# A change to a kernel

A Trainium2 kernel in raw Bass. Each change is traced through the code before it is run; then its result is given, and at the end why.

## The inputs

From the reference program:

~~~python
D_MODEL = 1024
BATCH = 1
SEQ = 512
DEPTH = 1
LRU_HEADS = 8
LRU_BLOCK = D_MODEL // 8
D_LRU = LRU_HEADS * LRU_BLOCK
CONV_GROUPS = 4
D_CONV = CONV_GROUPS * (D_MODEL // 8)
D_MIX = D_LRU + D_CONV
D_IN = 2 * D_LRU + 3 * D_CONV
IN_SPLITS = (D_LRU, 2 * D_LRU, 2 * D_LRU + D_CONV, 2 * D_LRU + 2 * D_CONV)
LRU_CONV_W = 4
LRU_PADS = ((LRU_CONV_W - 1, 0), (0, LRU_CONV_W - 1))
LRU_C = 8.0
SHORT_CONV_W = 3
PEER_HEADS = 8
PEER_QDIM = 256
PEER_HALF = PEER_QDIM // 2
N_KEYS = 128
N_EXPERTS = N_KEYS * N_KEYS
PEER_TOPK = 16
PEER_CHUNK = 128
LN_EPS = 1e-5
RMS_EPS = 1e-6
ALPHA = (2.0 * DEPTH) ** 0.25
BETA = (8.0 * DEPTH) ** -0.25
kernel_name = "hymba_griffin_shortconv_peer_encoder_block"
_drawn_inputs = setup_inputs
def setup_inputs(seed: int = 0) -> dict:
    key = jax.random.key(seed)
    ks = jax.random.split(key, 28)
    f32 = jnp.float32
    L = DEPTH
    def nrm(k, shape, scale):
        return jax.random.normal(k, shape, f32) * scale
    a0 = jax.random.uniform(ks[10], (L, 2, D_LRU), f32, minval=0.9, maxval=0.999)
    p = a0 ** (1.0 / LRU_C)
    lam = jnp.log(p) - jnp.log1p(-p)
    return {
        "x": nrm(ks[0], (BATCH, SEQ, D_MODEL), 1.0),
        "ln_emb_g": 1.0 + nrm(ks[1], (D_MODEL,), 0.02),
        "ln_emb_b": nrm(ks[2], (D_MODEL,), 0.02),
        "w_in": nrm(ks[3], (L, D_MODEL, D_IN), D_MODEL ** -0.5),
        "lru_conv_w": nrm(ks[4], (L, 2, LRU_CONV_W, D_LRU), LRU_CONV_W ** -0.5),
        "lru_conv_b": nrm(ks[5], (L, 2, D_LRU), 0.01),
        "lru_wa": nrm(ks[6], (L, 2, LRU_HEADS, LRU_BLOCK, LRU_BLOCK), LRU_BLOCK ** -0.5),
        "lru_ba": nrm(ks[7], (L, 2, D_LRU), 0.01),
        "lru_wx": nrm(ks[8], (L, 2, LRU_HEADS, LRU_BLOCK, LRU_BLOCK), LRU_BLOCK ** -0.5),
        "lru_bx": nrm(ks[9], (L, 2, D_LRU), 0.01),
        "lru_lambda": lam,
        "conv_w": nrm(ks[11], (L, SHORT_CONV_W, D_CONV), SHORT_CONV_W ** -0.5),
        "norm_lru_g": 1.0 + nrm(ks[12], (L, D_LRU), 0.02),
        "norm_conv_g": 1.0 + nrm(ks[13], (L, D_CONV), 0.02),
        "w_out": nrm(ks[14], (L, D_MIX, D_MODEL), BETA * D_MIX ** -0.5),
        "ln1_g": 1.0 + nrm(ks[15], (L, D_MODEL), 0.02),
        "ln1_b": nrm(ks[16], (L, D_MODEL), 0.02),
        "peer_wq": nrm(ks[17], (L, D_MODEL, PEER_HEADS * PEER_QDIM), D_MODEL ** -0.5),
        "peer_k1": nrm(ks[18], (L, N_KEYS, PEER_HALF), PEER_HALF ** -0.5),
        "peer_k2": nrm(ks[19], (L, N_KEYS, PEER_HALF), PEER_HALF ** -0.5),
        "peer_u": nrm(ks[20], (L, N_EXPERTS, D_MODEL), D_MODEL ** -0.5),
        "peer_v": nrm(ks[21], (L, N_EXPERTS, D_MODEL), BETA),
        "ln2_g": 1.0 + nrm(ks[22], (L, D_MODEL), 0.02),
        "ln2_b": nrm(ks[23], (L, D_MODEL), 0.02),
    }
def setup_inputs(seed=0):
    import zlib
    import numpy as np
    out = dict(_drawn_inputs(seed))
    spreads = {}
    factors = {'lru_ba': 20.279, 'lru_bx': 6.741, 'norm_conv_g': 2.694, 'ln2_g': 7.967, 'ln2_b': 8.217}
    for name, (base, spread) in spreads.items():
        noise = np.random.default_rng([zlib.crc32(name.encode()), seed]).standard_normal(out[name].shape)
        drawn = base * np.exp(spread * noise) if base else spread * noise
        out[name] = __import__('jax').numpy.asarray(drawn.astype(out[name].dtype))
    for name, factor in factors.items():
        out[name] = (out[name] * factor).astype(out[name].dtype)
    return out
~~~

## The kernel

This version passes the check below. Parts that the changes do not touch are left out, as marked.

~~~python
from contextlib import ExitStack
from dataclasses import dataclass
from typing import Callable
import numpy as np
import concourse.bass as bass
from concourse import mybir
F32 = mybir.dt.float32
F32R = mybir.dt.float32r
BF16 = mybir.dt.bfloat16
U32 = mybir.dt.uint32
I32 = mybir.dt.int32
ALU = mybir.AluOpType
ACT = mybir.ActivationFunctionType
AX = mybir.AxisListType
P = 128
T, D = 512, 1024
TB, KD = T // P, D // P
HALF_D = D // 2
# ... lines 19 to 23 left out
QH, TOPK = 8, 16
WIDE = NARROW = 4
CANDS = WIDE * TOPK + (TOPK - WIDE) * NARROW
KEYS = 128
SLOTS = QH * TOPK
# ... lines 29 to 31 left out
DT = TB - 1
DTOK = DT * P
QC = 2 * QH
QUERIES_LAST = 3
BY_QUERIES = QC + QUERIES_LAST
MADE = 96
RING = 3
EARLY_HEADS = 4
GELS = 4
ST = DT - 1
NT, HALF = 4, P // 2
PAIRS = KEYS // 2
# ... lines 44 to 46 left out
SELECT_AT = {ST: (0, 0, 0, 0, 1, 1, 1, 1), DT: (2, 2, 3, 3, 4, 4, 5, 5), 0: tuple(range(7, 15)),
# ... lines 48 to 51 left out
def far_plan():
    done, plan = 0, [0]
    for m in range(MADE):
        s = m - BY_QUERIES
        if not (s < FIRST_GATHER + 2 or 28 <= s < 36 or 9 < s < 15 and s % 2):
            done += 2 if 15 < s < 28 and s % 3 == 0 and done % 2 or s == 72 else 1
        plan.append(done)
    return plan
def scatters(m):
    if m < QC - 3:
        return 0
    if m < QC or m >= BY_QUERIES + BY_POOL:
        return 1 if m >= QC and m % 6 == 0 else 2
    return 1
SCATTERED_BY = [min(SLOTS, sum(scatters(e) for e in range(m))) for m in range(MADE + 1)]
# ... lines 67 to 71 left out
class Chain:
    def __init__(self, eng, sem):
        self.eng, self.sem, self.n = eng, sem, 0
# ... lines 75 to 81 left out
def build(nc, a, out, gates_dram, act_dram):
    ctx = ExitStack()
    with ctx:
        sem = lambda name: ctx.enter_context(nc.semaphore(name))
        sb = lambda name, shape, dt=F32: ctx.enter_context(nc.sbuf_tensor(name, shape, dt))
        bank = [ctx.enter_context(nc.psum_tensor(f"bank{i}", [P, 512], F32)) for i in range(8)]
        h = sb("h", [P, TB, D])
        ident = sb("ident", [P, P])
        iota = sb("iota", [P, KEYS])
        small = sb("small", [P, 4])
# ... lines 92 to 103 stand in the diff
        feed = ExpertFeed(a, sem, feed_room, act_dram, gates_dram)
        with ExitStack() as rs:
            rb = lambda name, shape, dt=F32: rs.enter_context(nc.sbuf_tensor(name, shape, dt))
            top = rb("top", [P, TB, QH, TOPK])
            pos = rb("pos", [P, TB, QH, TOPK], U32)
            key = rb("key", [P, TB, QH, 2, TOPK], U32)
            cells.hold(rb)
            with ExitStack() as st:
                asked = queries(nc, a, sem, st, bank, h, ident, iota, pB, xhi, xlo, acts, act_dram, top, pos, key, mixed,
                                cells, feed_room, feed_parts)
            made = gates(nc, sem, bank, ident, iota, acts, far, act_dram, top, pos, key, gates_dram, shared, feed, cells,
                         asked)
        with ExitStack() as st:
                used = experts(nc, a, sem, st, bank, h, small, acts, far, act_dram, feed, cells, made, out)
                with nc.Block() as block:
                    @block.sync
                    def _(eng):
                        mixed.sync(eng)
# ... lines 122 to 125 left out
                    def _(eng):
                        mixed.tensor(eng)
# ... lines 128 to 131 left out
                    def _(eng):
                        mixed.scalar(eng)
# ... lines 134 to 137 left out
                    def _(eng):
                        mixed.vector(eng)
# ... lines 140 to 143 left out
                    def _(eng):
                        mixed.gpsimd(eng)
# ... lines 146 to 149 left out
class Programs:
# ... lines 151 to 157 left out
    out_used: Callable | None = None
    inverted: Callable | None = None
class GateCells:
    ROWS = 16
    ZEROED = KEYS // ROWS
    def __init__(self, nc, sem, sb, gates_dram):
        self.nc = nc
        self.matrix = gates_dram
        self.flat = gates_dram.rearrange("c j b a (t o) -> (c j b a t) o", o=1)
        self.zeros = sb("gate_zeros", [P, 2 * P])
        self.token = sb("token", [P, 1])
        self.zeroed, self.listed, self.token_ready = sem("gates_zeroed"), sem("cells_listed"), sem("token_ready")
        self.landed = [sem(f"gates_landed{i}") for i in range(2)]
    def hold(self, sb):
# ... lines 172 to 174 left out
        self.pair = sb("gate_row_pairs", [P, SLOTS], U32)
        self.within = sb("place_in_pair", [P, 2])
    def number_tokens(self, eng):
        self.nc.gpsimd.iota(self.token[:, :], [[0, 1]], base=ST * P, channel_multiplier=1,
                            allow_small_or_imprecise_dtypes=True).then_inc(self.token_ready, 1)
    def zero(self, eng, n):
        at, pairs = slice(n * self.ROWS // 2, (n + 1) * self.ROWS // 2), self.ROWS // 2
        eng.dma_start(self.matrix[at, :, 2 * ST:2 * ST + 2, :, :].rearrange("c j b a t -> j c (b a t)"),
                      self.zeros[:, :].unsqueeze(1).broadcast_to([P, pairs, 2 * P])).then_inc(self.zeroed, 16)
    def place_tokens(self, eng, link):
        V = self.nc.vector
        eng.wait_ge(self.token_ready, 1)
        link(V.tensor_scalar(out=self.within[:, 0:1], in0=self.token[:, :], scalar1=float(ST * P + HALF),
                             scalar2=float(HALF), op0=ALU.is_ge, op1=ALU.mult))
        link(V.scalar_tensor_tensor(out=self.within[:, 1:2], in0=self.token[:, :], scalar=float(ST * P),
                                    in1=self.within[:, 0:1], op0=ALU.add, op1=ALU.add))
    def list_cells(self, eng, link, sel, q, n):
        V, at, size = self.nc.vector, slice(q * TOPK, (q + n) * TOPK), n * TOPK
        i, j, half = sel[:, 0, 0:size], sel[:, 1, 0:size], float(HALF)
        link(V.tensor_scalar(out=self.at[:, at], in0=i, scalar1=1.0, scalar2=None, op0=ALU.mult))
        link(V.tensor_scalar(out=self.pair[:, at], in0=self.at[:, at].bitcast(U32), scalar1=1, scalar2=None,
                             op0=ALU.logical_shift_right))
        link(V.scalar_tensor_tensor(out=self.row[:, at], in0=j, scalar=2.0 * DTOK / half, in1=i, op0=ALU.mult, op1=ALU.add))
        link(V.scalar_tensor_tensor(out=self.row[:, at], in0=self.pair[:, at], scalar=2.0 * DTOK * P / half - 2.0,
# ... lines 199 to 202 left out
    def scatter(self, eng, k):
        q = k // TOPK
        if k == 0:
            eng.wait_ge(self.zeroed, 16 * self.ZEROED)
        if k in (0, EARLY_HEADS * TOPK):
            eng.wait_ge(self.listed, 1 + k // (EARLY_HEADS * TOPK))
        if k % TOPK == 0 and q > 0:
            eng.wait_ge(self.landed[(q - 1) % 2], 16 * TOPK * ((q - 1) // 2 + 1))
# ... lines 211 to 213 left out
    def wait_for_all(self, eng):
        for i in range(2):
            eng.wait_ge(self.landed[i], 16 * TOPK * (QH // 2))
class ByChannel:
    def __init__(self, nc, sem, name, h, bank, ident, gain, shift, whole, hi, lo):
        self.nc, self.h, self.bank, self.ident = nc, h, bank, ident
        self.gain, self.shift, self.whole, self.hi, self.lo = gain, shift, whole, hi, lo
        self.turned, self.whole_ready, self.hi_ready, self.ready = (sem(f"{name}_{n}") for n in (
            "turned", "whole_ready", "hi_ready", "split"))
    def turn(self, eng, tb, k):
        ins = self.nc.tensor.transpose(self.bank[k][:, tb * P:(tb + 1) * P], self.h[:, tb, k * P:(k + 1) * P],
                                       self.ident[:, :])
        if tb == TB - 1:
            ins.then_inc(self.turned, 1)
# ... lines 228 to 238 left out
def in_one_place(nc, sb, name, shape):
    with nc.sbuf_tensor(name, shape, F32) as whole:
        pass
    return whole, sb(f"{name}_parts", shape, F32R)
def mixer(nc, a, sem, st, bank, h, ident, ones, iota, small, pB, cells, acts):
    V, S, G = nc.vector, nc.scalar, nc.gpsimd
    sb = lambda name, shape, dt=F32: st.enter_context(nc.sbuf_tensor(name, shape, dt))
    NW = 3
    hT_hi, hT_lo = acts.xhi, acts.xlo
    wbuf = [raw.rearrange("p (k c) -> p k c", k=KD) for raw in acts.raw[:NW]]
    w_hi, w_lo = acts.hi, acts.lo
    head_raw, head_parts = in_one_place(nc, sb, "head_weights", [P, D])
    wg = head_raw.rearrange("p (g i d c) -> p g i d c", g=2, i=2, d=2)
    wg_flat = head_raw.rearrange("p (g w) -> p g w", g=2)
    y, y_parts = in_one_place(nc, sb, "y", [P, MIX, T])
    ln = sb("ln", [P, 2, D])
# ... lines 255 to 258 left out
    prods = sb("conv_products", [P, T + 2])
    xc = sb("xc", [P, 2, 2, T])
    th = sb("th", [P, 2, 2, T])
    da = sb("da", [P, 2, T])
    dw = sb("dw", [P, 2, T])
    dq = sb("dq", [P, 2, T])
    hd = sb("hd", [P, 2, T])
    sq = sb("sq", [P, 2, T])
    wo, wo_parts = in_one_place(nc, sb, "wo", [P, MIX, D])
    raw_parts = (*acts.raw_parts, head_parts)
    spare = sb("y_hi", [P, MIX - 2 * len(raw_parts), T - P], F32R)
    halves_of = lambda raw: [raw[:, i * (T - P):(i + 1) * (T - P)] for i in range(2)]
    y_hi = [part for raw in raw_parts for part in halves_of(raw)] + [spare[:, i, :] for i in range(MIX - 2 * len(raw_parts))]
    wo_hi = [acts.xhi.rearrange("p (c k) t -> p c (k t)", c=4)[:, c, :] for c in range(4)]
    wo_hi += [acts.xlo.rearrange("p (c k) t -> p c (k t)", c=4)[:, c, :] for c in range(4)]
    wo_hi += [part.rearrange("p k e -> p (k e)") for part in (*acts.hi, *acts.lo)]
    wo_lo = [wo_parts[:, c, :] for c in range(MIX)]
    y_lo = [y_parts[:, c, P:T] for c in range(MIX)]
# ... lines 277 to 280 left out
    turner = ByChannel(nc, sem, "hT", h, bank, ident, pB[:, PC_EMB_G:PC_EMB_G + KD],
                       pB[:, PC_EMB_B:PC_EMB_B + KD], dq, hT_hi, hT_lo)
# ... lines 283 to 310 left out
    n_act = lambda n: sum(not b for b in by_dve[:n + 1])
    n_dve = lambda n: sum(by_dve[:n + 1])
# ... lines 313 to 324 left out
    def sync(eng):
        for tb in range(TB):
            eng.dma_start(h[:, tb, :], a["x"][0, tb * P:(tb + 1) * P, :]).then_inc(x_loaded[tb], 16)
        for n, c in enumerate(order):
            after(eng, w_lo_ready, n - NW + 1)
            eng.dma_start(acts.raw[n % NW][:, :], a["w_in_chunks"][c]).then_inc(w_loaded[n % NW], 16)
# ... lines 331 to 339 left out
    def gpsimd(eng):
# ... lines 341 to 345 left out
        G.iota(iota[:, :], [[1, KEYS]], base=0, channel_multiplier=0,
# ... lines 347 to 389 left out
        eng.wait_ge(turner.turned, KD)
# ... lines 391 to 409 left out
    def scalar(eng):
# ... lines 411 to 421 left out
        for k in range(KD):
# ... lines 423 to 482 left out
        for i, c in enumerate(made):
            S.activation(wo_hi[c], wo[:, c, :], ACT.Copy).then_inc(wo_hi_ready, 1)
            eng.wait_ge(y_ready, i + 1)
            S.activation(y_hi[c], y[:, c, P:T], ACT.Copy).then_inc(y_hi_ready, 1)
    def vector(eng):
# ... lines 488 to 510 left out
        for k in range(KD):
# ... lines 512 to 537 left out
        for j in range(CONV):
            n = 3 * j
            prod, acc = prods[:, 1:1 + T], hd[:, 0, :]
# ... lines 541 to 544 left out
            for k in range(SHORT_W):
                w = pB[:, PC_SHORT + k * CONV + j:][:, 0:1]
                src = prods[:, k:k + T]
# ... lines 548 to 557 left out
        for hd_i in range(HEADS + 1):
            if hd_i < HEADS:
# ... lines 560 to 563 left out
                for shift in range(LRU_W):
                    for d in range(2):
# ... lines 566 to 568 left out
                        to = slice(0, T - shift) if d else slice(shift, T)
                        src = slice(shift, T) if d else slice(0, T - shift)
# ... lines 571 to 609 left out
        def wo_lower(i):
# ... lines 611 to 617 left out
            V.tensor_tensor(out=y_lo[c], in0=y[:, c, P:T], in1=y_hi[c].bitcast(F32),
# ... lines 619 to 650 left out
    def tensor(eng):
        mm = nc.tensor.matmul
        eng.wait_ge(consts_ready, 1)
        for tb in range(TB):
            eng.wait_ge(norm_ready, tb + 1)
            for k in range(KD):
                turner.turn(eng, tb, k)
        def z_chunk(n):
# ... lines 659 to 666 left out
            for k in range(KD):
                if n == 0:
                    eng.wait_ge(turner.ready, k + 1)
                for w, x in ((w_hi, hT_hi), (w_hi, hT_lo), (w_lo, hT_hi)):
                    ins = mm(z_bank(n)[:, :], w[n % 2][:, k, :], x[:, k, :], start=(i == 0),
                             stop=(i == 3 * KD - 1))
# ... lines 673 to 759 left out
    def out_used(eng, tb):
        eng.wait_ge(o_used, tb + 1)
    def inverted(eng, tb):
        eng.wait_ge(var_ready, TB + tb + 1)
        G.tensor_tensor(out=rs[:, tb, :], in0=mv[:, tb, 1:2], in1=small[:, 2:3], op=ALU.add).then_inc(closing_chain, 1)
        eng.wait_ge(closing_chain, tb + 1)
# ... lines 766 to 772 stand in the diff
        shared = [in_one_place(nc, sb, f"u_raw{i}", [P, D]) for i in range(self.UB)]
# ... lines 774 to 793 stand in the diff
            eng.wait_ge(self.ready, m + 1)
            eng.dma_start(act_dram[c], self.gel[:, r % GELS - 1:r % GELS + 1, :].rearrange("p a t -> p (a t)")
                          ).then_inc(self.stored[c % 2], 16)
    def product(self, eng, m, r, b=2):
        eng.wait_ge(self.lo_ready, m + 1)
        after(eng, self.ready, m - 1)
        i = 0
        for k in range(KD):
            for u, x in ((self.hi, self.xhi), (self.hi, self.xlo), (self.lo, self.xhi)):
                ins = self.nc.tensor.matmul(self.bank[b + r % 2][:, 0:DTOK], u[r % 2][:, k, :], x[:, k, 0:DTOK],
# ... lines 804 to 811 stand in the diff
        eng.wait_ge(self.done, m + 1)
        self.nc.scalar.activation(self.gel[:, r % GELS, :], self.bank[b + r % 2][:, 0:DTOK],
                                  ACT.Gelu).then_inc(self.ready, 1)
    def gelu_to_store(self, eng, m, r, stores):
        after(eng, self.stored[r // 2 % 2], 16 * stores)
        self.gelu(eng, m, r)
    def lower(self, eng, m, r):
        eng.wait_ge(self.hi_ready, m + 1)
        self.nc.gpsimd.tensor_tensor(out=self.lo[r % 2][:, :, :], in0=self.by_channel(r),
                                     in1=self.hi[r % 2][:, :, :].bitcast(F32), op=ALU.subtract).then_inc(self.lo_ready, 1)
    def lower_by_vector(self, eng, m, r):
        eng.wait_ge(self.hi_ready, m + 1)
# ... lines 824 to 832 stand in the diff
        self.hit = sb(f"hit_{name}", [P, heads, TOPK, TOPK], BF16)
        self.sel = sb(f"sel_{name}", [P, 3, heads * TOPK])
        self.ex = sb(f"ex_{name}", [P, heads, TOPK])
        self.total = sb(f"total_{name}", [P, heads])
        self.less_max, self.exp_ready = sem(f"less_max_{name}"), sem(f"exp_ready_{name}")
    def constants(self, link):
        link(self.nc.vector.tensor_copy(self.iotab[:, :], self.iota[:, 0:TOPK]))
    def places(self, link, tb, q, n):
        V, heads = self.nc.vector, slice(q, q + n)
        V.tensor_tensor(out=self.ex[:, 0:n, :], in0=self.top[:, tb, heads, :],
                        in1=self.top[:, tb, heads, 0:1].broadcast_to([P, n, TOPK]),
                        op=ALU.subtract).then_inc(self.less_max, 1)
        chosen, size = self.pos[:, tb, heads, :], n * TOPK
        by_row, by_narrow = (self.place[:, i, 0:n, :] for i in range(2))
        V.tensor_scalar(out=by_row, in0=chosen, scalar1=4, scalar2=None, op0=ALU.logical_shift_right)
        link(V.tensor_scalar(out=by_narrow, in0=chosen, scalar1=2, scalar2=None, op0=ALU.logical_shift_right))
        link(V.tensor_copy(self.keyf[:, 0:n, :, :], self.key[:, tb, heads, :, :]))
        row, col = (self.placef[:, i, 0:size].rearrange("p (q k) -> p q k", k=TOPK) for i in range(2))
# ... lines 851 to 853 left out
        V.scalar_tensor_tensor(out=wide, in0=row, scalar=-float(TOPK), in1=chosen, op0=ALU.mult, op1=ALU.add)
        link(V.scalar_tensor_tensor(out=narrow, in0=row, scalar=-float(NARROW), in1=chosen, op0=ALU.mult, op1=ALU.add))
        link(V.scalar_tensor_tensor(out=col, in0=narrow, scalar=float(WIDE * (TOPK - NARROW)), in1=wide,
                                    op0=ALU.subtract, op1=ALU.max))
    def match(self, link, side, n):
        V, shape = self.nc.vector, [P, n * TOPK, TOPK]
        link(V.tensor_tensor(out=self.hit[:, 0:n, :, :].rearrange("p q k j -> p (q k) j"),
                             in0=self.placef[:, side, 0:n * TOPK].unsqueeze(2).broadcast_to(shape),
# ... lines 862 to 865 left out
    def weigh(self, link, side, n):
        hit = self.hit[:, 0:n, :, :]
        link(self.nc.vector.tensor_tensor(
            out=hit, in0=hit, in1=self.keyf[:, 0:n, side, :].unsqueeze(2).broadcast_to([P, n, TOPK, TOPK]), op=ALU.mult))
    def add_up(self, link, side, n):
        link(self.nc.vector.tensor_reduce(self.sel[:, side, 0:n * TOPK],
                                          self.hit[:, 0:n, :, :].rearrange("p q k j -> p (q k) j"), AX.X, ALU.add))
    def softmax(self, eng, link, count, n, dst):
# ... lines 874 to 877 left out
        return V.tensor_tensor(out=dst.rearrange("p (q k) -> p q k", q=n), in0=self.ex[:, 0:n, :],
                               in1=self.total[:, 0:n].unsqueeze(2).broadcast_to([P, n, TOPK]), op=ALU.mult)
    def list_rows(self, link, far):
        link(self.nc.vector.scalar_tensor_tensor(out=far.rows[:, :], in0=self.sel[:, 0, :], scalar=float(KEYS),
# ... lines 882 to 886 left out
class GatherPath:
    def __init__(self, nc, a, sem, sb, x):
        self.nc, self.x = nc, x
        self.table = a["peer_rows"]
        self.tile = [sb(f"gathered{i}", [P, 2 * D]) for i in range(RING)]
        self.rows = sb("expert_rows", [P, SLOTS], I32)
        self.gate = sb("expert_gates", [P, SLOTS])
        self.act = sb("expert_acts", [P, SLOTS])
        self.gel = sb("expert_gelus", [P, SLOTS])
        self.sum = sb("gather_sum", [P, D])
        self.listed = sem("rows_listed")
        self.loaded = [sem(f"tile_gathered{i}") for i in range(RING)]
        self.dotted, self.gelu_ready, self.weighed, self.added = (sem(n) for n in (
            "gather_dotted", "gather_gelu", "gather_weighed", "gather_added"))
# ... lines 901 to 908 left out
    def start(self, eng, q):
# ... lines 910 to 912 left out
        self.nc.gpsimd.indirect_dma_start(out=self.tile[q % RING][:, :], out_offset=None, in_=self.table,
                                          in_offset=bass.IndirectOffsetOnAxis(ap=self.rows[:, q:q + 1], axis=0),
                                          ).then_inc(self.loaded[q % RING], 16)
# ... lines 916 to 920 left out
    def dot(self, eng, q):
        half = self.tile[q % RING][:, 0:D]
        eng.wait_ge(self.loaded[q % RING], 16 * (q // RING + 1))
# ... lines 924 to 931 left out
    def add(self, eng, q):
        V, half, weight = self.nc.vector, self.tile[q % RING][:, D:2 * D], self.gel[:, q:q + 1]
        eng.wait_ge(self.weighed, q + 1)
        after(eng, self.added, q)
        if q == 0:
            ins = V.tensor_scalar(out=self.sum[:, :], in0=half, scalar1=weight, scalar2=None, op0=ALU.mult)
        else:
            ins = V.scalar_tensor_tensor(out=self.sum[:, :], in0=half, scalar=weight, in1=self.sum[:, :],
                                         op0=ALU.mult, op1=ALU.add)
        ins.then_inc(self.added, 1)
class ExpertFeed:
# ... lines 943 to 945 left out
    def __init__(self, a, sem, shared, act_dram, gates_dram):
        self.v_rows, self.act_dram = a["peer_rows"][:, D:2 * D], act_dram
        self.g_rows = gates_dram.rearrange("c j b a t -> c j (b a t)")
        at = 0
        def part(columns):
            nonlocal at
            at += columns
            return shared[:, at - columns:at]
        self.v_raw = [part(D) for _ in range(self.SLOT)]
        self.g_in = [part(2 * DTOK) for _ in range(self.G_PAIRS)]
        assert at <= self.GATE_ROWS * P
        self.v_loaded = [sem(f"v_loaded{i}") for i in range(self.SLOT)]
        self.g_loaded = [sem(f"g_loaded{i}") for i in range(self.G_PAIRS)]
        self.a_loaded = [sem(f"a_loaded{i}") for i in range(2)]
    def load_v(self, eng, n):
        r, b = n % self.SLOT, self.block_of(n)
        eng.dma_start(self.v_raw[r][:, :], self.v_rows[b * P:(b + 1) * P, :]).then_inc(self.v_loaded[r], 16)
    def hold_acts(self, sb):
        self.a_in = [sb(f"acts_in{i}", [P, 2 * DTOK]) for i in range(2)]
    def g_pair(self, n):
        if n < 2 * (KEYS - MADE):
            return n // 4 * 2 + n % 2
        return n // 2
    def last_of_pair(self, n):
        return n % 4 > 1 if n < 2 * (KEYS - MADE) else n % 2 == 1
    def load_g(self, eng, q):
        n = next(n for n in range(KEYS) if self.g_pair(n) == q)
        eng.dma_start(self.g_in[q % self.G_PAIRS][:, :], self.g_rows[self.block_of(n) // 2]
                      ).then_inc(self.g_loaded[q % self.G_PAIRS], 16)
    def gates_of(self, eng, n):
        q = self.g_pair(n)
        eng.wait_ge(self.g_loaded[q % self.G_PAIRS], 16 * (q // self.G_PAIRS + 1))
        return self.g_in[q % self.G_PAIRS].rearrange("p (b a t) -> p b a t", a=2, t=HALF)[:, :, self.block_of(n) % 2, :]
    def load_a(self, eng, c):
        eng.dma_start(self.a_in[c % 2][:, :], self.act_dram[c]).then_inc(self.a_loaded[c % 2], 16)
    def acts_of(self, eng, b):
        c = b // 2
        eng.wait_ge(self.a_loaded[c % 2], 16 * (c // 2 + 1))
        return self.a_in[c % 2][:, b % 2 * DTOK:(b % 2 + 1) * DTOK]
    def is_live(self, n):
        return n % 2 == 1 and n < 2 * (KEYS - MADE)
    def block_of(self, n):
        if n >= 2 * (KEYS - MADE):
            return n - (KEYS - MADE)
        return n // 2 + (MADE if n % 2 == 1 else 0)
# ... lines 991 to 1001 left out
def queries(nc, a, sem, st, bank, h, ident, iota, pB, xhi, xlo, acts, act_dram, top, pos, key, mixed, cells,
            room, room_parts):
    V, S, G = nc.vector, nc.scalar, nc.gpsimd
    UB = acts.UB
    sb = lambda name, shape, dt=F32: st.enter_context(nc.sbuf_tensor(name, shape, dt))
    NW = 3
    part = lambda of, i: of[:, i * D:(i + 1) * D].rearrange("p (k c) -> p k c", k=KD)
# ... lines 1009 to 1013 left out
    qT = sb("qT", [P, 2, T])
    rep = sb("rep", [P, TB, KEYS])
    best = sb("best", [P, 2, TB, TOPK])
    cand = sb("cand", [P, TB, CANDS])
    crep = sb("crep", [P, TB, CANDS])
    picks = Selection(nc, sem, sb, "early", EARLY_HEADS, iota, top, pos, key)
    PICK_AT = 2 * EARLY_HEADS - 1
    ln = sb("ln1", [P, 2, D])
    turner = ByChannel(nc, sem, "x", h, bank[4:] + bank[:4], ident, pB[:, PC_LN1_G:PC_LN1_G + KD],
                       pB[:, PC_LN1_B:PC_LN1_B + KD], qT, xhi, xlo)
# ... lines 1024 to 1026 left out
    wq_hi_ready, wq_lo_ready = sem("wq_hi_ready"), sem("wq_lo_ready")
    q_done, qT_ready, s_done, s_used = (sem(n) for n in ("q_done", "qT_ready", "scores_done", "scores_used"))
    chain = sem("dve_chain_queries")
    def sync(eng):
        def load_wq(n):
            after(eng, wq_lo_ready, n - NW + 1)
            eng.dma_start(room[:, n % NW * D:(n % NW + 1) * D], a["peer_wq_chunks"][n]).then_inc(wq_loaded[n % NW], 16)
# ... lines 1034 to 1042 stand in the diff
            eng.dma_start(ln[:, i, :], a[name][0].partition_broadcast(P)).then_inc(ln_loaded, 16)
        for n in range(QC):
            if n + NW < QC:
                load_wq(n + NW)
            acts.load_ahead(eng, n, n)
            acts.store(eng, n, n, act_dram)
        for m in range(QC, BY_QUERIES):
            acts.load_ahead(eng, m, m)
            acts.store(eng, m, m, act_dram)
    def scalar(eng):
        def wq_upper(n):
            eng.wait_ge(wq_loaded[n % NW], 16 * (n // NW + 1))
            after(eng, q_done, n - 1)
            S.activation(wq_hi[n % 2][:, :, :], wq[n % NW][:, :, :], ACT.Copy).then_inc(wq_hi_ready, 1)
        mixed.released(eng)
        wq_upper(0)
# ... lines 1059 to 1065 stand in the diff
        for n in range(QC):
            eng.wait_ge(q_done, n + 1)
            after(eng, s_done, n - 1)
# ... lines 1069 to 1080 stand in the diff
        def wq_lower(n):
            eng.wait_ge(wq_hi_ready, n + 1)
            G.tensor_tensor(out=wq_lo[n % 2][:, :, :], in0=wq[n % NW][:, :, :],
                            in1=wq_hi[n % 2][:, :, :].bitcast(F32), op=ALU.subtract).then_inc(wq_lo_ready, 1)
        for tb in range(TB):
            mixed.inverted(eng, tb)
            if tb < 2:
                wq_lower(tb)
        for n in range(QC):
# ... lines 1090 to 1093 left out
            if n == 0:
                eng.wait_ge(ln_loaded, 32)
                eng.wait_ge(turner.turned, KD)
# ... lines 1097 to 1102 left out
        for m in range(QC - 1, BY_QUERIES + 1):
            acts.lower(eng, m, m)
            if QC <= m < BY_QUERIES:
                for k in range(SCATTERED_BY[m], SCATTERED_BY[m + 1]):
                    cells.scatter(eng, k)
    def tensor(eng):
# ... lines 1109 to 1111 left out
        mixed.out_used(eng, DT - 1)
        for tb in range(DT):
            mixed.normalised(eng, tb)
            for k in free_first:
                turner.turn(eng, tb, k)
        mixed.out_used(eng, TB - 1)
        for tb in range(DT):
            for k in held_longer:
                turner.turn(eng, tb, k)
        mixed.normalised(eng, DT)
        for k in range(KD):
            turner.turn(eng, DT, k)
# ... lines 1124 to 1132 left out
        for n in range(QC):
# ... lines 1134 to 1136 left out
            for k in range(KD):
                if n == 0:
                    eng.wait_ge(turner.ready, k + 1)
                for w, x in ((wq_hi, xhi), (wq_hi, xlo), (wq_lo, xhi)):
                    ins = mm(bank[4 + n % 2][:, :], w[n % 2][:, k, :], x[:, k, :], start=(i == 0),
                             stop=(i == 3 * KD - 1))
# ... lines 1143 to 1150 left out
        for m in range(QC, BY_QUERIES):
            acts.product(eng, m, m)
    def vector(eng):
        link = Chain(eng, chain)
        for k in range(KD):
            turner.split(eng, k)
        picks.constants(link)
        def top16(src, spare, vals, places):
# ... lines 1159 to 1161 left out
            for tb in range(TB):
                V.max_index(places(tb)[:, 0:8], vals(tb)[:, 0:8], src(tb))
# ... lines 1164 to 1168 left out
            for tb in range(TB):
                ins = V.max_index(places(tb)[:, 8:16], vals(tb)[:, 8:16], spare(tb))
            return ins
        for n in range(QC):
            q, side = n // 2, n % 2
            eng.wait_ge(s_done, n + 1)
            top16(lambda tb: bank[6 + n % 2][:, tb * P:(tb + 1) * P], lambda tb: rep[:, tb, :],
                  lambda tb: best[:, side, tb, :], lambda tb: key[:, tb, q, side, :]).then_inc(s_used, 1)
            if side == 1:
                eng.wait_ge(s_used, n + 1)
                for rows, cols, at in ((slice(0, WIDE), slice(0, TOPK), slice(0, WIDE * TOPK)),
                                       (slice(WIDE, TOPK), slice(0, NARROW), slice(WIDE * TOPK, CANDS))):
# ... lines 1181 to 1185 left out
                link(top16(lambda tb: cand[:, tb, :], lambda tb: crep[:, tb, :],
                           lambda tb: top[:, tb, q, :], lambda tb: pos[:, tb, q, :]))
            if n == PICK_AT:
                cells.place_tokens(eng, link)
                picks.places(link, ST, 0, EARLY_HEADS)
                picks.match(link, 0, EARLY_HEADS)
                picks.choose(link, 0, EARLY_HEADS)
            elif n == PICK_AT + 1:
                picks.match(link, 1, EARLY_HEADS)
                picks.choose(link, 1, EARLY_HEADS)
            elif n == PICK_AT + 2:
                link(picks.softmax(eng, link, 1, EARLY_HEADS, cells.gate[:, 0:EARLY_HEADS * TOPK]))
                cells.list_cells(eng, link, picks.sel, 0, EARLY_HEADS)
    def released(eng):
        eng.wait_ge(q_done, QC)
        eng.wait_ge(s_done, QC)
        eng.wait_ge(qT_ready, QC)
        eng.wait_ge(wq_lo_ready, QC)
        eng.wait_ge(pool_chain, 2 * TB)
    return Programs(sync, tensor, scalar, vector, gpsimd, released)
# ... lines 1206 to 1212 stand in the diff
    ALL_GROUPS = GROUPS * ST
    assert LOW % (2 * LOW_PARTS) == 0 and (KEYS - LOW) % (2 * HIGH_PARTS) == 0
    groups_by = lambda s: min(max(s - HOT_AT, 0), HOT_STEPS) * ALL_GROUPS // HOT_STEPS
    groups_in = lambda s: range(groups_by(s), groups_by(s + 1))
    last_step = lambda b: next(s for s in range(STEPS) if groups_by(s + 1) >= (b + 1) * HALF_GROUPS)
    first_load = MADE - 8
    assert last_step(3) + PARTS < first_load + feed.SLOT - BY_QUERIES and SCATTERED_BY[first_load] == SLOTS
    weighed_by = lambda s: far.products(FAR_BY[BY_QUERIES + s])
    started_by = lambda s: far.started(FAR_BY[BY_QUERIES + s]) if s >= FIRST_GATHER else 0
    with ExitStack() as st:
        sb = lambda name, shape, dt=F32: st.enter_context(nc.sbuf_tensor(name, shape, dt))
# ... lines 1224 to 1232 stand in the diff
        hot_ready, hot_scaled, g_done, g_copied = (sem(n) for n in ("one_hot_ready", "one_hot_scaled", "g_done", "g_copied"))
        g_stored = [[sem(f"g_{part}_stored{i}") for part in ("low", "high")] for i in range(2)]
        nth = {tb: i for i, tb in enumerate(SELECT_AT)}
        heads_of = lambda tb: (EARLY_HEADS, QH - EARLY_HEADS) if tb == ST else (0, QH)
        def store_gates(eng, b, part):
            if part == 0:
                eng.wait_ge(g_copied, (b + 1) * HALF_GROUPS)
            high = int(part >= LOW_PARTS)
            rows, parts, first, nth_part = ((KEYS - LOW, HIGH_PARTS, LOW, part - LOW_PARTS) if high else
# ... lines 1242 to 1247 left out
        def vector(eng):
            link = Chain(eng, chain)
            asked.released(eng)
            picks.constants(link)
            def select(tb, part):
                q, n = heads_of(tb)
                if part == 0:
                    picks.places(link, tb, q, n)
                elif part in (1, 4):
                    picks.match(link, part // 4, n)
                elif part in (2, 5):
                    picks.weigh(link, part // 4, n)
                elif part in (3, 6):
                    if part == 3:
                        after(eng, selT_done, int(tb == 1))
                    picks.add_up(link, part // 4, n)
                elif tb == DT:
                    link(picks.softmax(eng, link, nth[DT] + 1, n, far.gate[:, :]))
                    picks.list_rows(link, far)
                elif tb == ST:
                    link(picks.softmax(eng, link, nth[tb] + 1, n, cells.gate[:, q * TOPK:(q + n) * TOPK]))
                    cells.list_cells(eng, link, sel, q, n)
                else:
                    picks.softmax(eng, link, nth[tb] + 1, QH, sel[:, 2, :]).then_inc(sel_ready, 1)
            def one_hots(n):
# ... lines 1273 to 1275 left out
                shape = [P, 2, NT, KEYS]
                V.tensor_tensor(out=hot[:, u, :, :, :],
                                in0=iota[:, :].unsqueeze(1).unsqueeze(1).broadcast_to(shape),
                                in1=selT[:, b, 0:2, t:t + NT].unsqueeze(3).broadcast_to(shape),
                                op=ALU.is_equal).then_inc(hot_ready, 1)
            for m in range(BY_QUERIES, MADE):
                s = m - BY_QUERIES
# ... lines 1283 to 1294 left out
        def gpsimd(eng):
            for s in range(STEPS):
                m = BY_QUERIES + s
                if s < BY_POOL:
                    acts.lower(eng, m + 1, m + 1)
                for q in range(started_by(s - 1), started_by(s)):
                    far.start(eng, q)
                for k in range(SCATTERED_BY[m], SCATTERED_BY[m + 1]):
                    cells.scatter(eng, k)
# ... lines 1304 to 1310 stand in the diff
                    b, t, u = n // GROUPS, n % GROUPS * NT, n % 2
                    eng.wait_ge(hot_ready, n + 1)
                    for i in range(NT):
                        ins = S.activation(hot[:, u, 0, i, :], hot[:, u, 0, i, :], ACT.Copy,
                                           scale=selT[:, b, 2, t + i:t + i + 1])
                    ins.then_inc(hot_scaled, 1)
                for tb, at in SELECT_AT.items():
                    if s == at[0] + 1:
                        picks.exponent(eng, nth[tb] + 1, heads_of(tb)[1])
# ... lines 1320 to 1329 left out
                for b in range(2 * ST - 1):
# ... lines 1331 to 1333 left out
                if s in TURN_AT:
                    b = TURN_AT[s]
                    eng.wait_ge(selT_done, b + 1)
                    S.activation(selT[:, b, :, :], bank[6][:, 0:3 * P].rearrange("p (a t) -> p a t", a=3),
                                 ACT.Copy).then_inc(selT_ready, 1)
        def tensor(eng):
            for m in range(BY_QUERIES, MADE):
                s = m - BY_QUERIES
                acts.product(eng, m, m)
                for n in groups_in(s):
# ... lines 1344 to 1346 left out
                    for i in range(NT):
                        ins = nc.tensor.matmul(bank[4 + u][:, i * KEYS:(i + 1) * KEYS], hot[:, u, 1, i, :],
                                               hot[:, u, 0, i, :], start=True, stop=True)
                    ins.then_inc(g_done, 1)
                if s in TURN_AT:
                    b = TURN_AT[s]
                    eng.wait_ge(sel_ready, b + 1)
                    after(eng, selT_ready, b)
                    for i in range(3):
# ... lines 1356 to 1361 stand in the diff
                part = s - last_step(2 * ST - 1) - 1
                if 0 <= part < PARTS:
                    store_gates(eng, 2 * ST - 1, part)
                acts.store(eng, m, m, act_dram)
                i = m - first_load
                for half in range(2):
                    if i == 0:
                        eng.wait_ge(g_stored[half][0], 16 * LOW_PARTS * ST)
                    elif i == feed.SLOT:
                        eng.wait_ge(g_stored[half][1], 16 * HIGH_PARTS * ST)
# ... lines 1372 to 1375 left out
        def released(eng):
            for half in range(2):
                eng.wait_ge(g_stored[half][0], 16 * LOW_PARTS * ST)
                eng.wait_ge(g_stored[half][1], 16 * HIGH_PARTS * ST)
# ... lines 1380 to 1383 left out
def experts(nc, a, sem, st, bank, h, small, acts, far, act_dram, feed, cells, made, out):
    V, S, G = nc.vector, nc.scalar, nc.gpsimd
    SLOT = feed.SLOT
    TAIL = 2 * (KEYS - MADE)
    STEPS = KEYS
    CLOSE = STEPS - SLOT
    LAST = (DT, *range(DT))
    is_live, block_of = feed.is_live, feed.block_of
    assert FAR_FROM % 2 == 1
    far_plan = [FAR_FROM + 2 * max(n - 2, 0) for n in range(TAIL + 1)]
    for n in range(TAIL, STEPS):
        far_plan.append(min(2 * SLOTS, far_plan[-1] + 1 + int(
# ... lines 1396 to 1399 left out
    sb = lambda name, shape, dt=F32: st.enter_context(nc.sbuf_tensor(name, shape, dt))
    v_raw = feed.v_raw
    ln = sb("ln2", [P, 2, D])
    feed.hold_acts(sb)
    v_hi = [sb(f"v_hi{i}", [P, D], F32R) for i in range(SLOT)]
    v_lo = [sb(f"v_lo{i}", [P, D], F32R) for i in range(SLOT)]
    w32 = sb("w32", [P, 2, DTOK])
    w_hi = [sb(f"w_hi{i}", [P, DTOK], F32R) for i in range(SLOT)]
    w_lo = [sb(f"w_lo{i}", [P, DTOK], F32R) for i in range(SLOT)]
# ... lines 1409 to 1417 left out
    y_done = sem("y_step_done")
    ln2_loaded, var_ready, rstd_ready, stored = (sem(n) for n in (
        "ln2_loaded", "var2_ready", "rstd2_ready", "out_stored"))
    y_ready, out_ready = sem("y_block_ready"), sem("out_half_ready")
    mean_ready, squares_ready = sem("mean2_ready"), sem("square_sums2_ready")
    chain = sem("dve_chain_experts")
    def sync(eng):
# ... lines 1425 to 1431 stand in the diff
                feed.load_v(eng, n + SLOT)
            eng.wait_ge(w_made, n + 1)
            if feed.last_of_pair(n) and feed.g_pair(n) + feed.G_PAIRS < PAIRS:
                feed.load_g(eng, feed.g_pair(n) + feed.G_PAIRS)
            if not is_live(n) and block_of(n) % 2 and block_of(n) + 4 < MADE:
                feed.load_a(eng, block_of(n) // 2 + 2)
            if n == TAIL:
# ... lines 1439 to 1446 left out
    def tensor(eng):
# ... lines 1448 to 1481 left out
        for n in range(CLOSE + 1):
            if is_live(n):
                acts.product(eng, block_of(n), block_of(n), 0)
# ... lines 1485 to 1487 left out
    def scalar(eng):
# ... lines 1489 to 1497 left out
        made.released(eng)
        v_upper(0)
        v_upper(1)
        for n in range(STEPS):
            m = block_of(n)
            more = is_live(n) and m + 1 < KEYS
# ... lines 1504 to 1510 stand in the diff
                v_upper(n + 2)
            if is_live(n):
                if n < 2 * GELS:
                    eng.wait_ge(acts.stored[m // 2 % 2], 16 * (MADE // GELS))
                else:
                    eng.wait_ge(w_made, n - 2 * GELS + 1)
# ... lines 1517 to 1521 left out
        for tb in range(DT):
            eng.wait_ge(mean_ready, tb + 1)
            S.activation(far.tile[tb][:, D:2 * D], h[:, tb, :], ACT.Square, bias=less_mean[:, tb:tb + 1],
# ... lines 1525 to 1532 left out
    def vector(eng):
# ... lines 1534 to 1538 left out
        def weights(n):
            if is_live(n):
                eng.wait_ge(acts.ready, block_of(n) + 1)
                act = acts.gel[:, block_of(n) % GELS, :]
            else:
                act = feed.acts_of(eng, block_of(n))
# ... lines 1545 to 1554 left out
        def step(n):
            m = block_of(n)
            more = is_live(n) and m + 1 < KEYS
# ... lines 1558 to 1591 left out
        def far_block(part):
            if part == 1:
                eng.wait_ge(far.added, SLOTS)
                link(V.scalar_tensor_tensor(out=h[:, DT, :], in0=h[:, DT, :], scalar=ALPHA, in1=far.sum[:, :],
# ... lines 1596 to 1607 left out
        for tb in range(DT):
# ... lines 1609 to 1615 left out
            V.tensor_scalar(out=less_mean[:, tb:tb + 1], in0=half_sum[:, tb, 0:1], scalar1=half_sum[:, tb, 1:2],
                            scalar2=-1.0 / D, op0=ALU.add, op1=ALU.mult).then_inc(mean_ready, 1)
            eng.wait_ge(mean_ready, tb + 1)
            centred = far.tile[tb][:, 0:D]
# ... lines 1620 to 1622 left out
            V.tensor_scalar(out=rs[:, tb, :], in0=square_sum[:, tb:tb + 1], scalar1=1.0 / D, scalar2=LN_EPS,
# ... lines 1624 to 1627 left out
def laid_out(inputs):
    of = lambda name: np.asarray(inputs[name])
    by_chunk = lambda w: w.reshape(KD, P, -1, P).transpose(2, 1, 0, 3).reshape(-1, P, D)
    by_channel = lambda names: np.concatenate([of(name).reshape(-1, P).T for name in names], axis=1)
    per_head = np.stack([of("lru_wa")[0], of("lru_wx")[0]])
    return {
        "peer_rows": np.concatenate([of("peer_u")[0], of("peer_v")[0]], axis=1),
        "peer_u_turned": of("peer_u").reshape(KEYS, P, KD, P).transpose(0, 3, 2, 1).reshape(KEYS * P, D),
# ... lines 1636 to 1641 left out
def kernel(**inputs):
# ... lines 1643 to 1653 left out
    out = nc.dram_tensor("out_0", (1, T, D), F32, kind="ExternalOutput").ap()
    gates_dram = nc.dram_tensor("gate_matrix", (PAIRS, P, 2 * DT, 2, HALF), F32, kind="Internal").ap()
    act_dram = nc.dram_tensor("activations", (MADE // 2, P, 2 * DTOK), F32, kind="Internal").ap()
# ... lines 1657 to 1659 left out
~~~

## The check

Each version is built for the chip and then run in the instruction-level simulator with its race detector on. The run must end, and the outputs must be finite and agree with the reference within bounds. A version can fail by a data race, a semaphore race, a deadlock, NaN or inf, wrong values, a read of memory that it has not written, or a refusal by the build. The simulator fills memory that was never written with NaN and refuses most reads of bytes that still belong to an earlier tile.

## Change 1, to the kernel above

~~~diff
--- before.py
+++ after.py
@@ -92,12 +92,14 @@
         ones = small[:, 3:4]
         pB = sb("pB", [P, PC_END])
         cells = GateCells(nc, sem, sb, gates_dram)
-        xhi = sb("xhi", [P, KD, T], F32R)
-        xlo = sb("xlo", [P, KD, T], F32R)
+        hi_room, xhi = in_one_place(nc, sb, "xhi", [P, KD, T])
+        lo_room, xlo = in_one_place(nc, sb, "xlo", [P, KD, T])
         acts = ActPipeline(nc, a, sem, sb, bank, xhi, xlo)
         with ExitStack() as st:
             mixed = mixer(nc, a, sem, st, bank, h, ident, ones, iota, small, pB, cells, acts)
         acts.hold_gelus(sb)
+        acts.hold_another(sb)
+        acts.hi_room, acts.lo_room = hi_room, lo_room
         far = GatherPath(nc, a, sem, sb, h[:, DT, :])
         feed_room, feed_parts = in_one_place(nc, sb, "gate_rows_then_feed", [P, ExpertFeed.GATE_ROWS * P])
         shared = feed_room.rearrange("p (i t) -> p i t", t=P)
@@ -766,7 +768,8 @@
         G.tensor_tensor(out=rs[:, tb, :], in0=rs[:, tb, :], in1=small[:, 0:1], op=ALU.pow).then_inc(rstd_ready, 1)
     return Programs(sync, tensor, scalar, vector, gpsimd, heads_done, normalised, out_used, inverted)
 class ActPipeline:
-    UB = 3
+    UB, LATE_UB = 3, 4
+    WIDENED = BY_QUERIES + UB
     def __init__(self, nc, a, sem, sb, bank, xhi, xlo):
         self.nc, self.bank, self.xhi, self.xlo = nc, bank, xhi, xlo
         self.turned_rows = a["peer_u_turned"]
@@ -774,20 +777,30 @@
         self.raw, self.raw_parts = ([pair[i] for pair in shared] for i in range(2))
         self.hi = [sb(f"ut_hi{i}", [P, KD, P], F32R) for i in range(2)]
         self.lo = [sb(f"ut_lo{i}", [P, KD, P], F32R) for i in range(2)]
-        self.loaded = [sem(f"u_loaded{i}") for i in range(self.UB)]
+        self.loaded = [sem(f"u_loaded{i}") for i in range(self.LATE_UB)]
         self.hi_ready, self.lo_ready = sem("ut_hi_ready"), sem("ut_lo_ready")
         self.done, self.ready = sem("act_done"), sem("gelu_ready")
         self.stored = [sem(f"act_stored{i}") for i in range(GELS // 2)]
+    def place(self, m):
+        if m < self.WIDENED:
+            return m % self.UB
+        j = (m - self.WIDENED) % self.LATE_UB
+        return (self.WIDENED + j - 1) % self.UB if j else self.UB
+    def turn(self, m):
+        return sum(self.place(x) == self.place(m) for x in range(m + 1))
+    def hold_another(self, sb):
+        self.raw.append(sb("u_raw3", [P, D]))
     def by_channel(self, r):
-        return self.raw[r % self.UB].rearrange("p (k e) -> p k e", k=KD)
+        return self.raw[self.place(r)].rearrange("p (k e) -> p k e", k=KD)
     def hold_gelus(self, sb):
         self.gel = sb("gel", [P, GELS, DTOK])
     def load(self, eng, m, r):
-        eng.dma_start(self.raw[r % self.UB][:, :], self.turned_rows[m * P:(m + 1) * P, :]
-                      ).then_inc(self.loaded[r % self.UB], 16)
+        eng.dma_start(self.raw[self.place(r)][:, :], self.turned_rows[m * P:(m + 1) * P, :]
+                      ).then_inc(self.loaded[self.place(r)], 16)
     def load_ahead(self, eng, m, r):
         eng.wait_ge(self.lo_ready, m + 1)
-        self.load(eng, m + self.UB, r)
+        ahead = m + (self.UB if m < BY_QUERIES else self.LATE_UB)
+        self.load(eng, ahead, ahead)
     def store(self, eng, m, r, act_dram):
         if m % 2:
             c = m // 2
@@ -804,8 +817,8 @@
                                             start=(i == 0), stop=(i == 3 * KD - 1))
                 i += 1
         ins.then_inc(self.done, 1)
-    def upper(self, eng, m, r, loads):
-        eng.wait_ge(self.loaded[r % self.UB], 16 * loads)
+    def upper(self, eng, m, r):
+        eng.wait_ge(self.loaded[self.place(r)], 16 * self.turn(r))
         after(eng, self.done, m - 1)
         self.nc.scalar.activation(self.hi[r % 2][:, :, :], self.by_channel(r), ACT.Copy).then_inc(self.hi_ready, 1)
     def gelu(self, eng, m, r, b=2):
@@ -824,9 +837,9 @@
         self.nc.vector.tensor_tensor(out=self.lo[r % 2][:, :, :], in0=self.by_channel(r),
                                      in1=self.hi[r % 2][:, :, :].bitcast(F32), op=ALU.subtract).then_inc(self.lo_ready, 1)
 class Selection:
-    def __init__(self, nc, sem, sb, name, heads, iota, top, pos, key):
+    def __init__(self, nc, sem, sb, name, heads, iota, top, pos, key, place=None):
         self.nc, self.iota, self.top, self.pos, self.key = nc, iota, top, pos, key
-        self.place = sb(f"place_{name}", [P, 2, heads, TOPK], U32)
+        self.place = place if place is not None else sb(f"place_{name}", [P, 2, heads, TOPK], U32)
         self.placef = sb(f"placef_{name}", [P, 2, heads * TOPK], BF16)
         self.keyf = sb(f"keyf_{name}", [P, heads, 2, TOPK], BF16)
         self.iotab = sb(f"iotab_{name}", [P, TOPK], BF16)
@@ -1034,9 +1047,9 @@
         mixed.released(eng)
         for n in range(NW):
             load_wq(n)
+        mixed.out_used(eng, TB - 1)
         eng.dma_start(keys[:, 0, :], a["peer_k1"][0]).then_inc(keys_loaded, 16)
         eng.dma_start(keys[:, 1, :], a["peer_k2"][0]).then_inc(keys_loaded, 16)
-        mixed.out_used(eng, TB - 1)
         for m in range(UB):
             acts.load(eng, m, m)
         for i, name in enumerate(("ln1_g", "ln1_b")):
@@ -1059,7 +1072,7 @@
         wq_upper(1)
         for k in range(KD):
             turner.shape(eng, k)
-        acts.upper(eng, 0, 0, 1)
+        acts.upper(eng, 0, 0)
         eng.wait_ge(kt_done, 1)
         S.activation(keysT[:, :, :], bank[6][:, 0:2 * P].rearrange("p (s k) -> p s k", s=2),
                      ACT.Copy).then_inc(kt_ready, 1)
@@ -1069,12 +1082,12 @@
             S.activation(qT[:, n % 2, :], bank[4 + n % 2][:, :], ACT.Copy).then_inc(qT_ready, 1)
             if n + 2 < QC:
                 wq_upper(n + 2)
-            acts.upper(eng, n + 1, n + 1, (n + 1) // UB + 1)
+            acts.upper(eng, n + 1, n + 1)
             if n == PICK_AT + 1:
                 picks.exponent(eng, 1, EARLY_HEADS)
             acts.gelu_to_store(eng, n, n, n // GELS)
         for m in range(QC, BY_QUERIES):
-            acts.upper(eng, m + 1, m + 1, (m + 1) // UB + 1)
+            acts.upper(eng, m + 1, m + 1)
             acts.gelu_to_store(eng, m, m, m // GELS)
     def gpsimd(eng):
         link = Chain(eng, pool_chain)
@@ -1206,7 +1219,6 @@
 def gates(nc, sem, bank, ident, iota, acts, far, act_dram, top, pos, key, gates_dram, shared, feed, cells, asked):
     V, S = nc.vector, nc.scalar
     STEPS = MADE - BY_QUERIES
-    UB = acts.UB
     LOW = feed.GATE_ROWS
     LOW_PARTS, HIGH_PARTS = 4, 6
     PARTS = LOW_PARTS + HIGH_PARTS
@@ -1224,9 +1236,10 @@
         by_half = lambda rows: rows.rearrange("p (c x) t -> p c (x t)", x=2).rearrange(
             "p c (h a t) -> p c h a t", h=2, a=2)
         stage = (by_half(shared), by_half(sb("stage", [P, KEYS - LOW, P])))
-        picks = Selection(nc, sem, sb, "late", QH, iota, top, pos, key)
+        places = acts.lo_room[:, 0:2, DTOK:T].bitcast(U32).rearrange("p s (h k) -> p s h k", k=TOPK)
+        picks = Selection(nc, sem, sb, "late", QH, iota, top, pos, key, places)
         sel = picks.sel
-        selT = sb("selT", [P, ST, 3, P])
+        selT = acts.hi_room[:, 0:3 * ST, DTOK:T].rearrange("p (b a) t -> p b a t", a=3)
         hot = sb("hot", [P, 2, 2, NT, KEYS])
         chain, sel_ready, selT_done, selT_ready = (sem(n) for n in (
             "dve_chain_gates", "sel_ready", "sel_transposed", "selT_ready"))
@@ -1304,7 +1317,7 @@
         def scalar(eng):
             for m in range(BY_QUERIES, MADE):
                 s = m - BY_QUERIES
-                acts.upper(eng, m + 1, m + 1, (m + 1) // UB + 1)
+                acts.upper(eng, m + 1, m + 1)
                 for q in range(weighed_by(s - 1), weighed_by(s)):
                     far.weigh(eng, q)
                 for n in groups_in(s):
@@ -1356,6 +1369,7 @@
                         ins = nc.tensor.transpose(bank[6][:, i * P:(i + 1) * P], sel[:, i, :], ident[:, :])
                     ins.then_inc(selT_done, 1)
         def sync(eng):
+            acts.load(eng, acts.WIDENED, acts.WIDENED)
             for m in range(BY_QUERIES, MADE):
                 s = m - BY_QUERIES
                 acts.load_ahead(eng, m, m)
@@ -1425,7 +1439,7 @@
         for i in range(GELS // 2):
             eng.wait_ge(acts.stored[i], 16 * (MADE // GELS))
         for n in range(STEPS):
-            if is_live(n) and block_of(n) + acts.UB < KEYS:
+            if is_live(n) and block_of(n) + acts.LATE_UB < KEYS:
                 acts.load_ahead(eng, block_of(n), block_of(n))
             if n + SLOT < STEPS:
                 eng.wait_ge(v_lo_ready, n + 1)
@@ -1504,7 +1518,7 @@
             for q in range(far.products(far_by(n - 1) if n else FAR_BY[MADE - 1]), far.products(far_by(n))):
                 far.weigh(eng, q)
             if more:
-                acts.upper(eng, m + 1, m + 1, (m + 1) // acts.UB + 1)
+                acts.upper(eng, m + 1, m + 1)
             if n == 0:
                 w_upper(n)
             if n + 2 < STEPS - 1:
~~~

### Trace

1. The hunks in order.
- build: `xhi`, `xlo` become pairs (F32 room, F32R parts) at one address. `acts.hold_another(sb)` adds `u_raw3`, 4096 B, between `gel` and `far`.
- ActPipeline: `LATE_UB = 4`, `WIDENED`, `place`, `turn`, a fourth `loaded` semaphore; `load_ahead` reaches four blocks from BY_QUERIES on; `upper` derives its own count.
- Selection: an optional `place` buffer.
- queries sync: `mixed.out_used(eng, TB - 1)` moves ahead of the key loads. The `upper` calls lose an argument.
- gates: late `place` moves to `lo_room[:, 0:2, DTOK:T]`, `selT` to `hi_room[:, 0:3 * ST, DTOK:T]`. Sync first issues `acts.load(eng, acts.WIDENED, acts.WIDENED)`.
- experts: the load guard uses `LATE_UB`.

2. Constants. TB = 4, DT = 3, DTOK = 384, ST = 2, QC = 16, BY_QUERIES = 19, MADE = 96, so WIDENED = 22. `UB` and `BY_QUERIES` are both bound when the class body runs.

3. Does `place` hand each load a free slot? Blocks 0 to 21 use m % 3, so 19, 20, 21 sit in 1, 2, 0. Block 22: j = 0, slot 3. Block 23: 22 % 3 = 1. Block 24: 23 % 3 = 2. Block 25: 24 % 3 = 0. Block 26 returns to 3. At m = 19 `load_ahead` waits `lo_ready` ≥ 20 and loads 23 into slot 1, which block 19 held; 20 gives 24 in slot 2, 21 gives 25 in slot 0, 22 gives 26 in slot 3. The last user is always block m. Its `upper` read came before its `lower` (`wait_ge(self.hi_ready, m + 1)`), and the load waits on that lower. No overwrite is possible.

4. Is every block loaded exactly once? Queries load 0..2 at first, then m = 0..18 load 3..21. Gates load 22, then m = 19..95 load 23..99. Experts' live blocks 96..123 load 100..127; block 124 fails `124 + 4 < 128`. Complete and without repeats.

5. Counts: `turn(19)` counts 1, 4, ..., 19 = 7, awaited as 112; `turn(23)` = 8, awaited as 128. `turn(22)` = 1 on `loaded[3]`, awaited as 16. Could two loads in flight share one semaphore? Load 23 is issued only after `lo_ready` ≥ 20, hence after `upper(19)` saw 112 on `loaded[1]`. The DMA page's warning about shared semaphores is thereby met.

6. A hang? Sync runs `load_ahead(m)` then `store(m)`. Load 22 has no wait of its own, and `upper(22)` is issued in gates at m = 21. Load 23 needs only lower 19. Every load from block 22 on goes out earlier relative to its consumer than with three slots, so no cycle forms.

7. `u_raw3` lies where the mixer's buffers were. By printed sizes it takes 6144..10240 past the mixer's base, inside `y` (4096..28672). Its first write is load 22, after sync has waited `out_used(TB - 1)` and `lo_ready` 19 and issued the earlier stores. `out_used` means that the products reading `y_lo` are finished and consumed. `hold_another` runs after the mixer took `acts.raw[:NW]`, so the longer list does not disturb it.

8. All later addresses move by 4096, except in gates behind the removed `place` and `selT`. `gel` 6144, `u_raw3` 4096, tiles 24576, four small arrays 2048, `sum` 4096 place the room at 40960 instead of 36864. The room has 28672 B if GATE_ROWS = 56 (the line is left out; 56 fits both divisibility asserts and seven D-wide parts). The early DMA writes 40960..53248 after `mixed.released`. Do they hit something live? `xc`, `th`, `da`, `dw` are head-loop scratch in this span, followed by `dq`, `hd`, `sq`; the old room already covered up to 65536. If the parts follow as raw, hi, lo, the added tail belongs to `wq_lo[1]`, which Pool writes after `mixed.inverted(eng, 1)`. That needs an output block's variance, hence all of `y`, hence all head scratch. Lines 255-258 and 1009-1013 are left out, so the exact overlap is not fixed by print, but nothing printed is live there.

9. The key buffer now falls roughly at 80 KB, where `wo` (75784 plus the left-out buffers) may still be read by the output matmuls. That would be a race under the old order; the moved `mixed.out_used(eng, TB - 1)` now precedes both key DMAs. Can the move deadlock? `o_used` comes from mixer work that needs no keys, whose sync loads were issued before. It cannot. `top`, `qT`, `rep` and the like are written behind `turner.turned` or `s_done`, and the turns on PE wait `out_used` too.

10. Does selT overwrite live `xhi`? Queries read `x[:, k, :]`, all 512 columns. In gates and experts `product` reads `x[:, k, 0:DTOK]`, columns 0..383 only. selT takes columns 384..511 of k = 0..5, disjoint bytes. Its write by ScalarE follows `wait_ge(selT_done, b + 1)`, incremented by a PE transpose queued after all query matmuls; the Trainium skill's TensorE page states that matmuls complete in program order. So the full-width reads are over.

11. The late `place` is written by VectorE at step 0, columns 384..511 of `xlo` k = 0, 1. Is a query matmul still reading them? `asked.released(eng)` comes first on VectorE: `wait_ge(q_done, QC)` with QC = 16 covers the last one. Closed there.

12. Shapes and types. `hi_room[:, 0:6, 384:512]` split with a = 3 gives [P, 2, 3, 128], the old selT shape. `lo_room` gives [P, 2, 128] as U32, split to [P, 2, 8, 16], the old place shape. Both keep partition dim 0 and 4-byte alignment. VectorE writes each place before reading it; selT is written whole by ACT Copy before `selT_ready`. The F32 views do not touch the F32R bytes that the gate and expert products read. Inputs still start in quadrant 0.

13. Space. In gates `u_raw3` adds 4096; place saves 2·8·16·4 = 1024 and selT saves 2·3·128·4 = 3072. The sum is exactly 0, so the gates total is that of the passing code. With 56 rows and SLOT = 4, gates comes to about 221 KB against about 213 KB in experts and less in queries, both after the growth, so those remain below a peak already built.

14. In gates `hot` starts 4096 lower relative to its stack (about 54344 instead of 58440), so it now overlaps the late `w_hi` slots as well as `w_lo`. ScalarE passes `made.released` before any `w_upper`; `g_stored` complete means the copies, thus `g_done`, thus every matmul read of `hot`, are over. `sel` also lies under `w_hi`, and its transposes precede the same chain. `w32` covers VectorE's selection scratch and the last bytes of `stage` there. No new hazard.

15. Leftover names: `UB` vanishes from gates, and its only printed user there was the replaced `upper` call. All printed `upper` calls have the new signature. Left-out lines could hold another, but none is shown.

16. Forecast: no fault found. The riskiest new access is the late `place` in `xlo`, closed by `eng.wait_ge(q_done, QC)`; next is the key load, closed by the moved `out_used`. The residual risk is in unprinted mixer buffers under the shifted room. A pass is expected.

Verdict before the run: it passes the check (chance of passing: 88 in 100).

### Result

The version passed the check. It also gave the right result on a Trainium2 chip.

## Why change 1 passed

A near version read memory that it had not written, or went out of bounds:

~~~text
RuntimeError: Attempt to read data for sbuf tensor wo_parts (id: 45) accessed memory that's potentially conflicting with
  - keys (line 1019, 
~~~

From that version to this one:

~~~diff
--- before.py
+++ after.py
@@ -1048,7 +1048,7 @@
         for n in range(NW):
             load_wq(n)
+        mixed.out_used(eng, TB - 1)
         eng.dma_start(keys[:, 0, :], a["peer_k1"][0]).then_inc(keys_loaded, 16)
         eng.dma_start(keys[:, 1, :], a["peer_k2"][0]).then_inc(keys_loaded, 16)
-        mixed.out_used(eng, TB - 1)
         for m in range(UB):
             acts.load(eng, m, m)
~~~

The place most likely to break is the address shift, not the new load slots. `hold_another` puts a 4096-byte `u_raw3` ahead of `far`, the feed room and the query buffers, so `keys` moves 4096 bytes up onto memory that the mixer used for `wo`.

The near version issued both key DMAs after `mixed.released(eng)` and three `load_wq` calls, before `mixed.out_used(eng, TB - 1)`. Its run stopped on a read of `wo_parts` that conflicted with `keys`. `wo_parts` is the F32R twin of `wo` from `in_one_place`, and `wo_lo` slices it. The reader is likely an output matmul, though the message does not print the instruction.

The only change to this version moves `out_used` above the key loads. That wait, `eng.wait_ge(o_used, tb + 1)` with tb = 3, makes sync wait until the last output block has been consumed, hence until its matmul reads are over. The DMA page says that semaphore waits happen on the issuing sequencer before dispatch, so the key DMAs cannot start earlier.

The rule comes from the code and the message: writes to a buffer moved onto an earlier phase's bytes must be ordered, here by a wait, after the last reads and writes of those bytes by that phase. The passing kernel keeps the old order without u_raw3's shift; its exact `keys` and `wo` addresses depend on left-out lines. This version passed in the simulator and on the chip.

The trace in hindsight. The forecast was right. Step 9 decided it: it placed `keys` over `wo` after the shift and named the moved `out_used` as the closing wait. The near run confirms that overlap; its message reports a conflicting read of `wo_parts`. One figure in step 13 does not hold: recounted from the printed sizes with the trace's own guesses, gates comes to about 213 KB, not 221 KB, which would be above the roughly 208 KiB that the SBUF page calls usable. Experts is then about level with gates, so step 13 did not show that it stays below a peak already built; the build that passed shows that it fits. The exact offset of 4096 bytes in gates does hold. Steps 8, 13 and 14 rested on guesses about left-out lines: GATE_ROWS = 56, SLOT = 4, the order of the room's parts and the buffers in `hold`. Step 9's 80 KB also needs unseen buffers. The pass settles the doubts left in steps 8 and 15 about live mixer bytes under the shifted room and about leftover callers; it does not show the guessed sizes.

To carry over. When a new allocation shifts later buffers over an earlier phase's memory, check for each early DMA into a shifted buffer that its queue is first ordered, here by a wait, after the last reader and the last writer of the bytes it now covers.
